# A change to a kernel

A Trainium2 kernel in Tile. Each change is traced through the code before it is run; then its result is given, and at the end why.

## The inputs

From the reference program:

~~~python
D_MODEL = 1024
BATCH = 1
SEQ = 256
DEPTH = 1
D_POOL = D_MODEL // 2
POOL_WINDOWS = (2, 4, 8, 16)
N_POOL_GROUPS = len(POOL_WINDOWS)
POOL_GROUP_DIM = D_POOL // N_POOL_GROUPS
V_HEAD_DIM = 64
N_HEADS = (D_MODEL // 2) // V_HEAD_DIM
D_ATTN = N_HEADS * V_HEAD_DIM
D_MIX = D_POOL + D_ATTN
QK_NOPE_DIM = 64
QK_ROPE_DIM = 32
QK_DIM = QK_NOPE_DIM + QK_ROPE_DIM
Q_LORA_RANK = D_MODEL // 4
KV_LORA_RANK = D_MODEL // 8
ROPE_THETA = 10000.0
Q_BLOCK = 128
D_IN_PROJ = D_POOL + Q_LORA_RANK + KV_LORA_RANK + QK_ROPE_DIM
N_EXPERTS = 32
TOP_K = 4
D_EXPERT = D_MODEL
SWIGLU_ALPHA = 1.702
SWIGLU_LIMIT = 7.0
MOE_BLOCK = 128
RMS_EPS = 1e-6
HEAD_DIM = 64
N_HEADS_2 = D_MODEL // HEAD_DIM
ML_HEADS = N_HEADS_2 // 4
FOX_HEADS = (N_HEADS_2 - ML_HEADS) // 2
MOBA_HEADS = N_HEADS_2 - ML_HEADS - FOX_HEADS
FOX_W = FOX_HEADS * HEAD_DIM
ML_W = ML_HEADS * HEAD_DIM
MOBA_W = MOBA_HEADS * HEAD_DIM
ML_CHUNK = 64
ML_CONV = 4
MOBA_BLOCK = 256
MOBA_TOPK = 3
ALIBI_MAX = 8.0
def setup_inputs(seed=0):
    out = dict(first_inputs(seed))
    for name, value in second_inputs(seed + 1).items():
        if name != "x":
            out[name + "_2"] = value
    return out
def setup_inputs(seed=0):
    import zlib
    import numpy as np
    out = dict(_drawn_inputs(seed))
    spreads = {}
    factors = {'b_gate_up': 8.0,
     'b_down': 8.0,
     'b_ada_2': 5.238,
     'norm1_g_2': 8.0,
     'norm2_g_2': 8.0,
     'fox_f_bias_2': 8.0,
     'fox_q_g_2': 8.0,
     'fox_k_g_2': 8.0,
     'ml_conv_b_2': 64.0,
     'ml_i_bias_2': 64.0,
     'ml_f_bias_2': 8.0,
     'ml_h_g_2': 53.041,
     'moba_q_g_2': 8.0,
     'moba_k_g_2': 8.0}
    for name, (base, spread) in spreads.items():
        noise = np.random.default_rng([zlib.crc32(name.encode()), seed]).standard_normal(out[name].shape)
        drawn = base * np.exp(spread * noise) if base else spread * noise
        out[name] = __import__('jax').numpy.asarray(drawn.astype(out[name].dtype))
    for name, factor in factors.items():
        out[name] = (out[name] * factor).astype(out[name].dtype)
    return out
~~~

## The kernel

This version passes the check below. Parts that the changes do not touch are left out, as marked.

~~~python
import math
from contextlib import contextmanager
import numpy as np
import concourse.bass as bass
import concourse.tile as tile
from concourse import mybir
from concourse._compat import with_exitstack
F32 = mybir.dt.float32
F32R = mybir.dt.float32r
BF = mybir.dt.bfloat16
I32 = mybir.dt.int32
U32 = mybir.dt.uint32
AF = mybir.ActivationFunctionType
OP = mybir.AluOpType
AX = mybir.AxisListType
PSUM = bass.MemoryType.PSUM
P = 128
T = 256
NT = 2
D = 1024
KD = 8
# ... lines 22 to 24 left out
NH = 8
FOX, ML, MOBA = 6, 4, 6
FF = 2816
EPS = 1e-6
# ... lines 29 to 31 left out
RING = 9
BIG = 4
RING_W = 2048
# ... lines 35 to 43 left out
def pack(inputs):
    arrays = {k: np.ascontiguousarray(v) for k, v in inputs.items()}
    cols = []
    for name, n in VECS:
        v = arrays.pop(name).reshape(-1)
        if v.size == 64:
            v = np.concatenate([v, v])
        cols.append(v.reshape(n, P).T)
    arrays["vecs"] = np.ascontiguousarray(np.concatenate(cols, axis=1))
# ... lines 53 to 60 stand in the diff
        self.dbg = dbg or {}
        self.const = ctx.enter_context(tc.tile_pool(name="const", bufs=1))
        self.ringp = ctx.enter_context(tc.tile_pool(name="ring", bufs=RING))
        self.depth = RING
        self.ps = ctx.enter_context(tc.tile_pool(name="ps", bufs=4, space=PSUM))
# ... lines 66 to 83 left out
    def nm(self, s):
        self.uid += 1
        return f"{s}_{self.uid}"
    def tl(self, pool, shape, tag, bufs=1, dt=F32):
        return pool.tile(shape, dt, name=self.nm(tag), tag=tag, bufs=bufs)
    def acc(self):
        return self.ps.tile([P, 512], F32, name=self.nm("acc"), tag="acc", bufs=4)
    def tr(self):
        return self.ps.tile([P, 512], F32, name=self.nm("tr"), tag="tr", bufs=4)
    def plan(self, key, src, shape):
        self.loads.append((key, src, shape))
    def pump(self):
        while self.issued < len(self.loads) and self.issued < self.released + self.depth:
            key, src, shape = self.loads[self.issued]
# ... lines 98 to 124 left out
    def chunk(self, key):
        return self.tiles[key]
    def free(self, n=1):
        self.released += n
        self.pump()
# ... lines 130 to 133 left out
    def vcol(self, name, i=0, n=1):
        o = COLS[name] + i
        return self.vt[:, o:o + n]
    def mm(self, out, l, r, start, stop):
        self.nc.tensor.matmul(out, lhsT=l, rhs=r, start=start, stop=stop, skip_group_check=True)
    def mm3(self, out, l, r, start, stop):
        self.mm(out, l[0], r[0], start, False)
        self.mm(out, l[1], r[0], False, False)
        self.mm(out, l[0], r[1], False, stop)
    def split(self, w, pin=False, pool=None, gain=None):
        nc = self.nc
        n = 1
        for d in w.shape[1:]:
            n *= d
        if pool is None:
            t = self.ringp.tile([P, RING_W], F32R, name=self.nm("wp"), tag="w", bufs=RING)
            hi, lo = t[:, :n], t[:, RING_W // 2:RING_W // 2 + n]
        else:
            hi, lo = (self.tl(pool, [P, 1024], t, 3, F32R)[:, :n] for t in ("wh", "wl"))
        if len(w.shape) == 3:
            hi, lo = (t.rearrange("p (a b) -> p a b", a=w.shape[1]) for t in (hi, lo))
        ins = []
        if gain is None:
            ins.append(nc.scalar.copy(hi, w))
            ins.append(nc.vector.tensor_tensor(lo, w, hi, op=OP.subtract))
        else:
            for i in range(w.shape[1]):
                ins.append(nc.scalar.activation(hi[:, i], w[:, i], AF.Copy, scale=gain[:, i:i + 1]))
                ins.append(nc.vector.scalar_tensor_tensor(lo[:, i], w[:, i], gain[:, i:i + 1], hi[:, i], op0=OP.mult,
                                                          op1=OP.subtract))
        if pin:
            for i in ins:
                self.tc.keep_in_program_order(i)
        return hi, lo
    def rsqrt_act(self, pool, v, tag, n=1):
# ... lines 169 to 171 left out
        nc.scalar.activation(r, v, AF.Ln, bias=self.eps, scale=1.0)
        nc.scalar.activation(r, r, AF.Exp, bias=0.0, scale=-0.5)
        nc.vector.tensor_scalar(v, v, EPS, None, op0=OP.add)
        if n == 1:
            nc.vector.scalar_tensor_tensor(t, r, v, r, op0=OP.mult, op1=OP.mult)
        else:
            nc.vector.tensor_tensor(t, r, r, op=OP.mult)
# ... lines 179 to 189 stand in the diff
            if n == 1:
                nc.vector.scalar_tensor_tensor(t, y, v, y, op0=OP.mult, op1=OP.mult)
            else:
                nc.vector.tensor_tensor(t, y, y, op=OP.mult)
                nc.vector.tensor_tensor(t, t, v, op=OP.mult)
            nc.vector.scalar_tensor_tensor(y, t, (3.0, 12.0, 768.0)[i], y, op0=OP.subtract, op1=OP.mult)
        return y
    def meansq(self, dst, src, n, scratch):
        self.nc.scalar.activation(scratch, src, AF.Square, bias=0.0, scale=1.0 / math.sqrt(n), accum_out=dst)
    def rows_T(self, src, nk, k0, tt, hi, lo):
        nc = self.nc
        for g in range(0, nk, 4):
# ... lines 202 to 208 left out
    def plan_loads(self):
        a = self.a
        w = a["w_in"].rearrange("l (k p) n -> p (l k) n", p=P)
        for k in range(0, KD, 4):
            self.plan(("w_r", k), w[:, k:k + 4, 512:928], [P, 4, 416])
        self.plan("bias", a["b_gate_up"].rearrange("l e n -> (l e) n"), [96, 2048])
        for k in range(0, KD, 4):
            self.plan(("w_u", k), w[:, k:k + 4, 0:512], [P, 4, 512])
        self.plan("w_q_b", a["w_q_b"].rearrange("l (k p) n -> p (l k) n", p=P), [P, 2, 768])
        self.plan("w_kv_b", a["w_kv_b"].rearrange("l p n -> p (l n)"), [P, 1024])
        self.plan("w_pool", a["w_pool"].rearrange("l g c d -> c (l g) d"), [P, 4, P])
        wo = a["w_out"].rearrange("l (k p) n -> p (l k) n", p=P)
        for k in range(0, KD, 2):
            self.plan(("w_out", k), wo[:, k:k + 2, :], [P, 2, 1024])
# ... lines 223 to 230 stand in the diff
        wg = a["w_gate_up"].rearrange("l e (k p) n -> p (l e) k n", p=P)
        wd = a["w_down"].rearrange("l e (k p) n -> p (l e) k n", p=P)
        for e in range(E):
            for k in range(KD):
                self.plan(("gu", e, k), wg[:, e, k, :], [P, 2048])
            for k in range(0, KD, 2):
                self.plan(("dn", e, k), wd[:, e, k:k + 2, :], [P, 2, 1024])
        w = a["w_in_2"].rearrange("l (k p) n -> p (l k) n", p=P)
        off = {"fq": (0, 384), "fk": (384, 384), "fv": (768, 390), "mqk": (1158, 512), "mv": (1670, 256),
               "mo": (1926, 264), "bq": (2190, 384), "bk": (2574, 384), "bv": (2958, 384)}
        for g in PROJ:
# ... lines 242 to 253 stand in the diff
            self.plan(("fg", b), w[:, :, b * 256:(b + 1) * 256], [P, KD, 256])
            self.plan(("fu", b), w[:, :, FF + b * 256:FF + (b + 1) * 256], [P, KD, 256])
            self.plan(("fd", b), wd[:, 2 * b:2 * b + 2, :], [P, 2, 1024])
    def constants(self):
        nc, a, c = self.nc, self.a, self.const
        self.eps = c.tile([P, 1], F32, name="eps")
        nc.vector.memset(self.eps, EPS)
        self.table(6)
        self.x = c.tile([P, NT, D], F32, name="x")
        xs = a["x"].rearrange("b (t p) d -> p (b t) d", p=P)
        for tt in range(NT):
            nc.sync.dma_start(self.x[:, tt, :], xs[:, tt, :])
# ... lines 266 to 271 left out
        self.ident = c.tile([P, P], F32, name="ident")
        nc.gpsimd.memset(self.ident, 1.0)
        nc.gpsimd.affine_select(self.ident, self.ident, pattern=[[1, P]], compare_op=OP.is_equal, fill=0.0, base=0,
                                channel_multiplier=-1)
    def constants2(self):
        nc, a, c = self.nc, self.a, self.const
        self.dist = ji = c.tile([P, T], F32, name="ji")
        nc.gpsimd.iota(ji, pattern=[[1, T]], base=0, channel_multiplier=-1, allow_small_or_imprecise_dtypes=True)
# ... lines 280 to 282 left out
        nc.vector.tensor_scalar(self.tri, ji[:, :P], 0.0, None, op0=OP.is_ge)
        self.stri = c.tile([P, P], F32, name="stri")
        nc.vector.tensor_scalar(self.stri, ji[:, :P], 0.0, None, op0=OP.is_gt)
        self.ones = c.tile([P, P], F32, name="ones")
        nc.vector.memset(self.ones, 1.0)
# ... lines 288 to 293 stand in the diff
        nc.gpsimd.iota(self.iota_c, pattern=[[1, CAP]], base=1, channel_multiplier=0, allow_small_or_imprecise_dtypes=True)
    def rope_tables(self, hp):
        g = self.nc.gpsimd
# ... lines 297 to 300 left out
        for i in range(16):
            g.tensor_scalar(ang[:, :, i], pf, float(np.float32(10000.0) ** np.float32(-i / 16.0)), None, op0=OP.mult)
        k = self.tl(hp, [P, NT, 16], "kk")
        t = self.tl(hp, [P, NT, 16], "kt")
# ... lines 305 to 344 left out
    def attention(self, pool, n, scores, bias_of, val, scale, finish, bank, between=None):
        nc = self.nc
        for h in range(0, n, 2):
            s = self.tl(pool, [P, 2, 384], "s", 2)
            m = self.tl(pool, [P, 4], "m", 3)
            r = self.tl(pool, [P, 2, 2], "sm", 3)
            t = self.tl(pool, [P, 2, 384], "pt", 2)
            for i in range(2):
                p = bank()
                scores(h + i, p)
                b = bias_of(h + i)
                nc.vector.tensor_tensor_reduce(out=s[:, i, :P], in0=p[:, :P], in1=b[:, P:], scale=scale, scalar=-3.0e38,
                                               op0=OP.add, op1=OP.max, accum_out=m[:, 2 * i:2 * i + 1])
                nc.vector.tensor_tensor_reduce(out=s[:, i, P:], in0=p[:, P:384], in1=b, scale=scale, scalar=-3.0e38,
                                               op0=OP.add, op1=OP.max, accum_out=m[:, 2 * i + 1:2 * i + 2])
                nc.vector.tensor_scalar(m[:, 2 * i:2 * i + 2], m[:, 2 * i:2 * i + 2], -1.0, None, op0=OP.mult)
                for a, b, j in ((0, P, 0), (P, 384, 1)):
                    nc.scalar.activation(s[:, i, a:b], s[:, i, a:b], AF.Exp, bias=m[:, 2 * i + j:2 * i + j + 1], scale=1.0,
                                         accum_out=r[:, j, i:i + 1])
            for i in range(2):
                p = self.tr()
                for j in range(3):
                    nc.tensor.transpose(p[:, j * P:(j + 1) * P], s[:, i, j * P:(j + 1) * P], self.ident)
                nc.scalar.copy(t[:, i, :], p[:, :384])
            nc.vector.reciprocal(r, r)
            p = self.tr()
            for i in range(2):
                v0, v1 = val(h + i, 0), val(h + i, 1)
                o = i * 64
                self.mm(p[:, o:o + 64], t[:, i, 0:P], v0, i == 0, True)
                self.mm(p[:, P + o:P + o + 64], t[:, i, P:2 * P], v0, False, False)
                self.mm(p[:, P + o:P + o + 64], t[:, i, 2 * P:], v1, False, True)
            if between:
                between()
            finish(h, p[:, :T].rearrange("p (t h d) -> p t h d", t=2, h=2), r[:, :, :, None].to_broadcast([P, 2, 2, 64]))
    def head(self):
        nc, c = self.nc, self.const
        tl = self.tl
        with self.tc.tile_pool(name="hp", bufs=1, reuse_waits="tile") as hp:
            scr = tl(hp, [P, D], "scr", 1, BF)
            Hh = self.big([P, KD, T], F32R)
            Hl = self.big([P, KD, T], F32R)
            ms = tl(hp, [P, NT], "msa")
            ET = mybir.EngineType
            ga = lambda k: self.vcol("g_attn_norm", k, 2)
            wr = lambda k: self.split(self.chunk(("w_r", k - k % 4))[:, k % 4:k % 4 + 2, :], pool=hp, gain=ga(k))
            with self.ordered(ET.Activation, ET.DVE):
# ... lines 392 to 394 left out
                ws = [wr(0), wr(2), wr(4)]
# ... lines 396 to 416 left out
            ms = tl(hp, [P, NT, 2], "msq")
# ... lines 418 to 435 left out
            qT = self.big([96, NH, T])
            kT = self.big([96, NH, T])
# ... lines 438 to 473 left out
            def scores(h, p):
# ... lines 475 to 480 left out
            def wout(k0, gain):
                for n in range(2):
                    ps = [self.acc(), self.acc()]
                    for k in range(k0, k0 + 4, 2):
                        w = self.chunk(("w_out", k))[:, :, n * 512:(n + 1) * 512]
                        w = self.split(w, False, hp, self.vcol(gain, k - k0, 2))
                        for tt in range(NT):
                            for j in range(2):
                                l = (Mh[:, k + j, tt * P:(tt + 1) * P], Ml[:, k + j, tt * P:(tt + 1) * P])
                                self.mm3(ps[tt], l, (w[0][:, j], w[1][:, j]), k + j == k0, k + j == k0 + 3)
                        if n:
                            self.free()
# ... lines 493 to 495 left out
                    yield
            def fill():
                yield from self.pool_out(hp, u, Mh, Ml, scr)
                yield from wout(0, "g_out_pool")
# ... lines 500 to 506 stand in the diff
            ms = tl(hp, [P, NT], "mso")
            for tt in range(NT):
                self.meansq(ms[:, tt:tt + 1], ya[:, tt, :], 512, scr[:, 0:512])
            r = self.rsqrt_act(hp, ms, "o", NT)
# ... lines 511 to 514 left out
            for _ in wout(4, "g_out_attn"):
                pass
            self.dump("x1", self.x)
    def pool_setup(self, hp):
        nc, tl, a = self.nc, self.tl, self.a
# ... lines 520 to 522 left out
        self.bp = bp = tl(hp, [1, 512], "bp")
# ... lines 524 to 540 left out
        nc, tl = self.nc, self.tl
# ... lines 542 to 550 left out
        for tt in range(NT):
            nc.scalar.activation(u[:, tt, :], pu[tt], AF.Copy, scale=rx[:, tt:tt + 1])
        return u
    def pool_out(self, hp, u, Mh, Ml, scr):
        nc, tl, mg = self.nc, self.tl, self.mg
# ... lines 556 to 569 left out
        for tt in range(NT):
# ... lines 571 to 573 left out
        ms = tl(hp, [P, NT], "msp")
        for tt in range(NT):
            self.meansq(ms[:, tt:tt + 1], yp[tt], 512, scr[:, 512:1024])
        r = self.rsqrt_act(hp, ms, "p", NT)
        for tt in range(NT):
            yps = tl(hp, [P, 512], "ht", 2)
            nc.vector.tensor_scalar(yps, yp[tt], r[:, tt:tt + 1], -0.5, op0=OP.mult, op1=OP.mult)
            self.rows_T(yps, 4, 0, tt, Mh, Ml)
        yield
    def ada_setup(self):
        nc, c = self.nc, self.const
        self.cs = c.tile([P, KD], F32, name="cs")
        v = self.vcol("c_2", 0, KD)
        nc.scalar.activation(self.cs, v, AF.Exp, bias=0.0, scale=-1.0)
        nc.vector.tensor_scalar(self.cs, self.cs, 1.0, None, op0=OP.add)
        nc.vector.reciprocal(self.cs, self.cs)
# ... lines 590 to 627 stand in the diff
        nc.vector.scalar_tensor_tensor(self.A1, self.mod[:, 8:16], 1.0, self.vcol("norm1_g_2", 0, KD), op0=OP.add,
                                       op1=OP.mult)
        self.qg = c.tile([P, 2], F32, name="qg")
        for i, n in enumerate(("fox", "moba")):
            nc.vector.scalar_tensor_tensor(self.qg[:, i:i + 1], self.vcol(n + "_q_g_2"), 0.125 * RS * RS,
                                           self.vcol(n + "_k_g_2"), op0=OP.mult, op1=OP.mult)
    def rowbc(self, dst, colsl, scale=1.0):
        nc = self.nc
        for n in range(2):
            p = self.tr()
            for j in range(4):
                k = n * 4 + j
                self.mm(p[:, j * P:(j + 1) * P], colsl[:, k:k + 1].to_broadcast([P, P]), self.ident, True, True)
            nc.scalar.activation(dst[:, n * 512:(n + 1) * 512], p, AF.Copy, scale=scale)
    def route(self, mp):
        nc, c, tl = self.nc, self.const, self.tl
# ... lines 644 to 649 left out
        pc, rs = [], []
        for tt in range(NT):
# ... lines 652 to 657 left out
            scr = tl(mp, [P, D], "gc", 1, BF)
            ms = tl(mp, [P, 1], "msf", 2)
# ... lines 660 to 663 left out
        for tt in range(NT):
# ... lines 665 to 673 left out
        for tt in range(NT):
# ... lines 675 to 685 left out
        for tt in range(NT):
# ... lines 687 to 694 left out
        for tt in range(NT):
            nc.vector.tensor_tensor(self.hl[:, tt, :], pc[tt], self.hh[:, tt, :], op=OP.subtract)
        for tt in range(NT):
# ... lines 698 to 707 left out
        for tt in range(NT):
# ... lines 709 to 732 left out
    def moe(self):
        nc, c, tl = self.nc, self.const, self.tl
        self.deepen(RING + BIG)
        with self.tc.tile_pool(name="mp", bufs=1, reuse_waits="tile") as mp:
# ... lines 737 to 776 left out
            def gate_up(e):
                g, i = divmod(e, GRP)
                pg, pu = self.acc(), self.acc()
                for k in range(KD):
                    w = self.chunk(("gu", e, k))
                    for d, o in ((pg, 0), (pu, 1024)):
                        for s in range(2):
                            nc.tensor.matmul(d[64 * s:64 * s + 64, :], lhsT=xg[g][:, k, i * CAP:(i + 1) * CAP],
                                             rhs=w[:, o + s * 512:o + (s + 1) * 512], start=k == 0, stop=False,
                                             skip_group_check=True)
                    self.free()
                for d, o in ((pg, 0), (pu, 1024)):
                    for s in range(2):
                        nc.tensor.matmul(d[64 * s:64 * s + 64, :], lhsT=self.selb[:, e:e + 1].to_broadcast([96, CAP]),
                                         rhs=self.bb[:, o + s * 512:o + (s + 1) * 512], start=False, stop=True,
                                         skip_group_check=True)
                pend[e] = self.swiglu(mp, pg, pu)
            def down(e):
# ... lines 795 to 801 left out
                for k in range(KD):
                    w = self.chunk(("dn", e, k - k % 2))
                    for s in range(2):
                        nc.tensor.matmul(pd[64 * s:64 * s + 64, :], lhsT=aT[:, k % 4, (k // 4) * 64:(k // 4) * 64 + 64],
                                         rhs=w[:, k % 2, s * 512:(s + 1) * 512], start=k == 0, stop=k == KD - 1,
                                         skip_group_check=True)
# ... lines 808 to 839 left out
            for e in range(E):
# ... lines 841 to 852 left out
                    scat_T(e // GRP + 1)
                if e == 2:
                    b_down()
# ... lines 856 to 861 stand in the diff
        nc = self.nc
        gc = mp.tile([P, 512], F32, name=self.nm("gc"), tag="gc", bufs=1)
        sg = mp.tile([P, 512], F32, name=self.nm("sg"), tag="sg", bufs=1)
        uc = mp.tile([P, 512], F32, name=self.nm("uc"), tag="uc", bufs=1)
        nc.vector.tensor_scalar(gc, pg, 7.0, None, op0=OP.min)
        nc.scalar.activation(sg, gc, AF.Tanh, scale=0.851)
# ... lines 868 to 871 left out
    def overflow(self, mp):
# ... lines 873 to 911 left out
        with tc.If(m > CAP):
            hT = self.tl(mp, [P, KD, T], "xg", 2)
            for tt in range(NT):
                h = self.tl(mp, [P, D], "Pg", 1)
                nc.vector.tensor_tensor(h, self.hh[:, tt, :], self.hl[:, tt, :], op=OP.add)
                for g in range(0, KD, 4):
                    p = self.tr()
                    for j in range(4):
                        nc.tensor.transpose(p[:, j * P:(j + 1) * P], h[:, (g + j) * P:(g + j + 1) * P], self.ident)
                    nc.vector.tensor_tensor(hT[:, g:g + 4, tt * P:(tt + 1) * P], p.rearrange("p (a b) -> p a b", a=4),
                                            self.vcol("g_ffn_norm", g, 4)[:, :, None].to_broadcast([P, 4, P]), op=OP.mult)
            self.hT2 = hT
            with tc.For_i(0, E, 1) as e:
# ... lines 925 to 949 stand in the diff
                        nc.scalar.activation(t[:, j, :], p[:, j * P:(j + 1) * P], AF.Identity,
                                             bias=sh[:, g + j:g + j + 1], scale=A[:, g + j:g + j + 1])
                    else:
                        nc.vector.tensor_scalar(t[:, j, :], p[:, j * P:(j + 1) * P], A[:, g + j:g + j + 1],
                                                sh[:, g + j:g + j + 1], op0=OP.mult, op1=OP.add)
                dh, dl = (d[:, g:g + 4, tt * P:(tt + 1) * P] for d in (Xh, Xl))
# ... lines 956 to 971 stand in the diff
            Xh = self.big([P, KD, T], F32R)
            Xl = self.big([P, KD, T], F32R)
# ... lines 974 to 1006 stand in the diff
                                        r[:, tt * FOX:(tt + 1) * FOX, None].to_broadcast([P, FOX, 64]), op=OP.mult)
                q = self.tr()
                for j in range(3):
                    nc.tensor.transpose(q[:, j * P:(j + 1) * P], sq[:, tt, j * P:(j + 1) * P], self.ident)
                qv = q[:, :384].rearrange("p (a b) -> p a b", a=3)
                if gain is None:
# ... lines 1013 to 1019 stand in the diff
            p = self.tr()
            for tt in range(NT):
                nc.tensor.transpose(p[:, tt * P:(tt + 1) * P], y[:, tt, :], self.ident)
            if gain is not None:
                t = tl([P, T], "yt", 2)
                nc.vector.tensor_scalar(t, p[:, :T], gain, None, op0=OP.mult)
            else:
                t = p[:, :T]
            nc.scalar.copy(Yh[:, k, :], t)
            nc.vector.tensor_tensor(Yl[:, k, :], t, Yh[:, k, :], op=OP.subtract)
# ... lines 1030 to 1032 left out
        fv = tl([P, NT, 384], "v")
        mo = tl([P, NT, 256], "mo")
# ... lines 1035 to 1073 left out
        sel = lambda i: self.ident[0:10, i:i + 1].to_broadcast([10, P])
        def qkmm(p, qT, kT, pr, b, last):
            q, k = qT[b:b + 64, pr], kT[b:b + 64, pr]
            self.mm(p[:, 0:P], q[:, 0:P], k[:, 0:P], True, last)
            self.mm(p[:, P:384], q[:, P:T], k, False, last)
        def add_row(p, i, start):
            self.mm(p[:, 0:P], sel(i), rT[:, 0:P], start, True)
            self.mm(p[:, P:384], sel(i), rT, False, True)
        def fin(k0):
            def f(h, p, r):
                y = tl([P, NT, P], "yp", 2)
# ... lines 1085 to 1105 stand in the diff
                            k = 4 * h + 2 * q + kk
                            lh, ll = (t[:, kk, c * P:(c + 1) * P] for t in s)
# ... lines 1108 to 1115 stand in the diff
            for c in range(4):
                y = qk[:, c, :]
                nc.vector.tensor_scalar(y, xc[:, c, 0:T], self.vcol("ml_conv_w_2", c), self.vcol("ml_conv_b_2", c),
                                        op0=OP.mult, op1=OP.add)
                for j in range(1, 4):
                    nc.vector.scalar_tensor_tensor(y, xc[:, c, j:j + T], self.vcol("ml_conv_w_2", 4 * j + c), y,
                                                   op0=OP.mult, op1=OP.add)
# ... lines 1123 to 1133 stand in the diff
            for h in range(ML):
                p = self.tr()
                add_row(p, 6 + h, True)
                s = tl([P, 384], "s", 2)
                g = gm[:, h, :]
                nc.vector.tensor_tensor_reduce(out=s[:, :P], in0=p[:, :P], in1=self.mask[:, P:], scale=1.0, scalar=0.0,
                                               op0=OP.add, op1=OP.max, accum_out=g[:, 0:1])
                nc.vector.tensor_tensor_reduce(out=s[:, P:], in0=p[:, P:384], in1=self.mask, scale=1.0, scalar=0.0,
# ... lines 1142 to 1149 left out
                self.mm(p[:, P:384], qk[b:b + 64, h // 2, P:T], qk[b:b + 64, 2 + h // 2, :], True, True)
# ... lines 1151 to 1153 left out
                p = self.tr()
                for j in range(3):
                    nc.tensor.transpose(p[:, j * P:(j + 1) * P], s[:, j * P:(j + 1) * P], self.ident)
                t = tl([P, 384], "pt", 2)
                nc.scalar.copy(t, p[:, :384])
                p = self.tr()
                v0, v1 = mv[:, 0, h * 64:(h + 1) * 64], mv[:, 1, h * 64:(h + 1) * 64]
# ... lines 1161 to 1167 stand in the diff
            nc.scalar.activation(em, em, AF.Exp, bias=0.0, scale=-1.0)
            nc.vector.scalar_tensor_tensor(den, den, -1.0, den, op0=OP.mult, op1=OP.max)
            nc.vector.tensor_tensor(den, den, em, op=OP.max)
# ... lines 1171 to 1177 left out
            r = self.rsqrt(bp, msn.rearrange("p h t -> p (h t)"), ML * NT, "n", 1.0 / 64)
            f = tl([P, ML, NT], "f")
            nc.vector.scalar_tensor_tensor(f, r.rearrange("p (h t) -> p h t", t=2), 0.5 * RS, den, op0=OP.mult,
# ... lines 1181 to 1236 stand in the diff
        nb = FF // 256
        act = {}
        def up(b):
            ps = [self.tr(), self.tr()]
            for i, key in enumerate((("fg", b), ("fu", b))):
                w = self.chunk(key)
                for q in range(2):
                    wh, wl = self.split(w[:, 4 * q:4 * q + 4, :])
                    for j in range(2):
                        o = ps[j][:, i * T:(i + 1) * T]
                        for kk in range(4):
# ... lines 1248 to 1253 left out
            al = self.tl(bp, [P, 2, T], ("qT0", "kT0")[b % 2], 1, F32R)
# ... lines 1255 to 1263 left out
        def down(b):
            w = self.chunk(("fd", b))
            ah, al = act.pop(b)
            ws = []
# ... lines 1268 to 1281 left out
        for tt in range(NT):
# ... lines 1283 to 1319 left out
~~~

## The check

Each version is built for the chip and then run in the instruction-level simulator with its race detector on. The run must end, and the outputs must be finite and agree with the reference within bounds. A version can fail by a data race, a semaphore race, a deadlock, NaN or inf, wrong values, a read of memory that it has not written, or a refusal by the build. The simulator fills memory that was never written with NaN and refuses most reads of bytes that still belong to an earlier tile. Tile gives a tile its slot at its first write; tiles of one tag take their slots in the order in which the code first writes them, while other ready work may be reordered; a deadlock over slots is found when the kernel is built. The race detector takes semaphore waits and drains, with what follows from them, as order. Queue order serves between TensorE's matmuls and transposes, except in the row-tile case below; on another engine it does not order a compute instruction's write after an earlier compute instruction's read, whatever the distance. It also counts as data races, when nothing orders them, two engines on one PSUM bank and 32-partition quadrant, reads included; two matmuls from different row tiles of one tiling mode into one bank and quadrant; and two Pool instructions in which different Q7 cores both read or both write the same 16 partitions, the cores being counted from each operand's start partition. A wait on an engine's compute instruction covers its earlier compute instructions. Most reads of SBUF or PSUM bytes last written under another tensor's name are refused, padding included.

## Change 1, to the kernel above

~~~diff
--- before.py
+++ after.py
@@ -53,8 +53,13 @@
     arrays["rowv"] = np.concatenate([arrays.pop(name).reshape(1, -1) for name in ROWS], axis=1)
     return arrays
 RS = -1.0 / 8192
-PROJ = ("fv", "mo", "fq", "fk", 6, "mqk", "mv", 4, "bq", "bk", "bv", 6)
+PROJ = ("fv0", 6, "fv1", 2, "mo0", "mo1", "fq0", "fq1", "fk0", "fk1", "mqk0", 2, "mqk1", 1, "mv0", 1, "mv1",
+        "bq0", "bq1", "bk0", "bk1", "bv0", "bv1")
+ADA = [(0, 2048, k, 1) for k in range(8)] + [(2048, 2048, k, 1) for k in range(8)] + [
+    (4096, 1024, k, 2) for k in range(0, 8, 2)] + [(5120, 1024, k, 2) for k in range(0, 8, 2)]
 ADA_EARLY = 8
+PIN = False
+NADA = 5
 class Net:
     def __init__(self, ctx, tc, a, out, dbg=None):
         self.tc, self.nc, self.a, self.out = tc, tc.nc, a, out
@@ -179,11 +184,12 @@
             nc.vector.tensor_tensor(t, t, v, op=OP.mult)
         nc.vector.scalar_tensor_tensor(t, t, 3.0, r, op0=OP.subtract, op1=OP.mult)
         return t
-    def rsqrt(self, pool, v, n, tag, scale=1.0):
+    def rsqrt(self, pool, v, n, tag, scale=1.0, eps=True):
         nc = self.nc
         y = self.tl(pool, [P, n], "rs" + tag, 2)
         t = self.tl(pool, [P, n], "rt" + tag, 2)
-        nc.vector.tensor_scalar(v, v, scale, EPS, op0=OP.mult, op1=OP.add)
+        if eps:
+            nc.vector.tensor_scalar(v, v, scale, EPS, op0=OP.mult, op1=OP.add)
         nc.vector.tensor_scalar(t.bitcast(I32), v.bitcast(I32), 1, None, op0=OP.arith_shift_right)
         nc.vector.tensor_scalar(y.bitcast(I32), t.bitcast(I32), -1.0, 1597463007.0, op0=OP.mult, op1=OP.add)
         for i in range(3):
@@ -223,8 +229,8 @@
         wa = a["w_ada_2"].rearrange("l (k p) n -> p (l k) n", p=P)
         def ada(n):
             for i in range(self.adap_n, self.adap_n + n):
-                g, k = divmod(i, KD)
-                self.plan(("ada", g, k), wa[:, k, g * 2048:(g + 1) * 2048], [P, 2048])
+                o, m, k, j = ADA[i]
+                self.plan(("ada", i), wa[:, k:k + j, o:o + m], [P, j, m])
             self.adap_n += n
         self.adap_n = 0
         ada(ADA_EARLY)
@@ -242,12 +248,13 @@
             if isinstance(g, int):
                 ada(g)
                 continue
-            o, n = off[g]
-            for h in range(2):
-                self.plan((g, h), w[:, 4 * h:4 * h + 4, o:o + n], [P, 4, n])
+            o, n = off[g[:-1]]
+            h = int(g[-1])
+            self.plan((g[:-1], h), w[:, 4 * h:4 * h + 4, o:o + n], [P, 4, n])
         w = a["w_out_2"].rearrange("l (k p) n -> p (l k) n", p=P)
         for k in range(0, KD, 2):
             self.plan(("wo2", k), w[:, k:k + 2, :], [P, 2, 1024])
+        ada(4)
         w = a["w_gate_up_2"].rearrange("l (k p) n -> p (l k) n", p=P)
         wd = a["w_down_2"].rearrange("l (k p) n -> p (l k) n", p=P)
         for b in range(FF // 256):
@@ -288,6 +295,7 @@
         self.mask = c.tile([P, T], F32, name="mask")
         nc.vector.memset(self.mask[:, :P], 0.0)
         nc.vector.tensor_scalar(self.mask[:, P:], ji[:, :P], 0.0, NEG, op0=OP.is_gt, op1=OP.mult)
+        nc.vector.tensor_scalar(ji, ji, -float(P), None, op0=OP.add)
         self.iota_e = c.tile([P, E], F32, name="iota_e")
         nc.gpsimd.iota(self.iota_e, pattern=[[1, E]], base=0, channel_multiplier=0, allow_small_or_imprecise_dtypes=True)
         self.iota_c = c.tile([P, CAP], F32, name="iota_c")
@@ -500,7 +508,7 @@
             f = fill()
             def between():
                 next(f)
-                self.ada_step(hp, 2)
+                self.ada_step(2)
             self.attention(hp, NH, scores, lambda h: self.mask, lambda h, kt: v[:, kt, h, :], 96.0 ** -0.5, finish,
                            self.acc, between)
             self.deepen(RING + 2)
@@ -590,38 +598,39 @@
         nc.vector.tensor_tensor(self.cs, self.cs, v, op=OP.mult)
         self.mod = c.tile([P, 48], F32, name="mod")
         self.mr = c.tile([P, 512], F32, name="mr")
-        self.adap = {}
         self.adan = 0
-    def ada_step(self, pool, n):
-        for _ in range(n):
-            self.ada(pool, *divmod(self.adan, KD))
-            self.adan += 1
-    def ada(self, pool, g, k):
-        nc = self.nc
-        if k == 0:
-            self.adap[g] = self.tr()
-        p = self.adap[g]
-        w = self.chunk(("ada", g, k))
-        for j in range(4):
-            i = nc.tensor.matmul(p[32 * j:32 * j + 32, :], lhsT=self.cs[:, k:k + 1].to_broadcast([P, 32]),
-                                 rhs=w[:, j * 512:(j + 1) * 512], start=k == 0, stop=k == KD - 1, skip_group_check=True,
-                                 tile_position=(0, 32 * j))
-            if j == 0:
-                self.tc.keep_in_program_order(i)
-        self.free()
-        if k == KD - 1:
-            nc.scalar.copy(self.mr, p)
-    def ada_finish(self, g):
-        nc = self.nc
+    def ada_step(self, n):
+        nc = self.nc
+        for i in range(self.adan, self.adan + n):
+            o, m, k, nk = ADA[i]
+            if k == 0:
+                self.adap = self.tr()
+            w = self.chunk(("ada", i))
+            for kk in range(k, k + nk):
+                for j in range(m // 512):
+                    ins = nc.tensor.matmul(self.adap[32 * j:32 * j + 32, :], lhsT=self.cs[:, kk:kk + 1].to_broadcast([P, 32]),
+                                           rhs=w[:, kk - k, j * 512:(j + 1) * 512], start=kk == 0, stop=kk == KD - 1,
+                                           skip_group_check=True, tile_position=(0, 32 * j))
+                    if kk == k and j == 0:
+                        self.tc.keep_in_program_order(ins)
+            self.free()
+            if k + nk == KD:
+                nc.scalar.copy(self.mr[:m // 16], self.adap[:m // 16])
+        self.adan += n
+    def ada_finish(self, o, m):
+        nc = self.nc
+        n = m // 512
         p = self.tr()
         for i in range(4):
-            nc.tensor.transpose(p[:, i * P:(i + 1) * P], self.mr[:, i * P:(i + 1) * P], self.ident)
-        nc.vector.tensor_tensor(self.mod[:, 16 * g:16 * g + 16].rearrange("p (j i) -> p i j", i=4),
-                                p.rearrange("p (i j x) -> p i j x", i=4, j=4)[:, :, :, 0],
-                                self.vcol("b_ada_2", 16 * g, 16).rearrange("p (j i) -> p i j", i=4), op=OP.add)
+            nc.tensor.transpose(p[:, i * 32 * n:(i + 1) * 32 * n], self.mr[:32 * n, i * P:(i + 1) * P],
+                                self.ident[:32 * n, :32 * n])
+        c = o // P
+        nc.vector.tensor_tensor(self.mod[:, c:c + 4 * n].rearrange("p (j i) -> p i j", i=4),
+                                p[:, :P * n].rearrange("p (i j x) -> p i j x", i=4, j=n)[:, :, :, 0],
+                                self.vcol("b_ada_2", c, 4 * n).rearrange("p (j i) -> p i j", i=4), op=OP.add)
     def late_constants(self):
         nc, c = self.nc, self.const
-        self.ada_finish(0)
+        self.ada_finish(0, 2048)
         self.gF = c.tile([P, D], F32, name="gF")
         nc.gpsimd.dma_start(self.gF, self.a["g_final"].rearrange("(o n) -> o n", o=1).to_broadcast([P, D]))
         self.A1 = c.tile([P, KD], F32, name="A1")
@@ -856,6 +865,8 @@
                 if e == 19:
                     scatter(e)
                     self.overflow(mp)
+            w = self.chunk(("fv", 0))
+            self.pre = [self.split(w[:, 2 * q:2 * q + 2, :], True) for q in range(2)]
             scatter(E - 1)
             self.dump("x2", self.x)
     def swiglu(self, mp, pg, pu):
@@ -925,25 +936,17 @@
                 n = nc.values_load(self.cnt[0:1, bass.ds(e, 1)], min_val=0, max_val=T)
                 with tc.If(n > CAP):
                     expert(e)
-    def norm_rows(self, bp, tag):
-        nc = self.nc
-        out = []
-        for tt in range(NT):
-            scr = self.tl(bp, [P, D], "ht", 2, BF)
-            ms = self.tl(bp, [P, 1], "ms" + tag, 2)
-            self.meansq(ms, self.x[:, tt, :], D, scr)
-            out.append(self.rsqrt(bp, ms, 1, tag))
-        return out
-    def modulate(self, bp, Xh, Xl, A, sh, tag):
-        nc = self.nc
-        rs = self.norm_rows(bp, tag)
-        for tt in range(NT):
-            xn = self.tl(bp, [P, D], "q4", 3)
-            nc.vector.tensor_scalar(xn, self.x[:, tt, :], rs[tt], RS, op0=OP.mult, op1=OP.mult)
-            for g in range(0, KD, 4):
+    def scaled_rows(self, dst, src, r):
+        nc = self.nc
+        nc.scalar.activation(dst[:, :512], src[:, :512], AF.Copy, scale=r)
+        nc.vector.tensor_scalar(dst[:, 512:], src[:, 512:], r, None, op0=OP.mult)
+    def modulate(self, bp, xn, Xh, Xl, A, sh):
+        nc = self.nc
+        for g in range(0, KD, 4):
+            for tt in range(NT):
                 p = self.tr()
                 for j in range(4):
-                    nc.tensor.transpose(p[:, j * P:(j + 1) * P], xn[:, (g + j) * P:(g + j + 1) * P], self.ident)
+                    nc.tensor.transpose(p[:, j * P:(j + 1) * P], xn[tt][:, (g + j) * P:(g + j + 1) * P], self.ident)
                 t = self.tl(bp, [P, 4, P], "ht", 2)
                 for j in range(4):
                     if j % 2:
@@ -956,16 +959,37 @@
                 nc.scalar.copy(dh, t)
                 nc.vector.tensor_tensor(dl, t, dh, op=OP.subtract)
     def block2(self):
-        nc, x = self.nc, self.x
+        nc, x, tl = self.nc, self.x, self.tl
+        ET = mybir.EngineType
         with self.tc.tile_pool(name="bp", bufs=1, reuse_waits="tile") as bp:
-            rs = self.norm_rows(bp, "z")
-            for tt in range(NT):
-                nc.vector.tensor_scalar(rs[tt], rs[tt], RS, None, op0=OP.mult)
-                nc.vector.scalar_tensor_tensor(x[:, tt, :], x[:, tt, :], rs[tt], self.gF, op0=OP.mult, op1=OP.mult)
+            scr = tl(bp, [P, D], "scr", 1, BF)
+            y = [tl(bp, [P, D], "q4", 3) for tt in range(NT)]
+            s = [tl(bp, [P, 4], "sz", 2) for tt in range(NT)]
+            v = [tl(bp, [P, 2], "vz", 2) for tt in range(NT)]
+            for tt in range(NT):
+                for h in range(2):
+                    sl = slice(h * 512, (h + 1) * 512)
+                    nc.vector.tensor_tensor(y[tt][:, sl], x[:, tt, sl], self.gF[:, sl], op=OP.mult)
+                    self.meansq(s[tt][:, h:h + 1], x[:, tt, sl], D, scr[:, sl])
+                    self.meansq(s[tt][:, 2 + h:3 + h], y[tt][:, sl], D, scr[:, sl])
+            r1 = []
+            for tt in range(NT):
+                nc.vector.tensor_tensor(v[tt], s[tt].rearrange("p (a b) -> p a b", a=2)[:, :, 0],
+                                        s[tt].rearrange("p (a b) -> p a b", a=2)[:, :, 1], op=OP.add)
+                nc.vector.tensor_scalar(v[tt][:, 0:1], v[tt][:, 0:1], EPS, None, op0=OP.add)
+                nc.vector.scalar_tensor_tensor(v[tt][:, 1:2], v[tt][:, 0:1], EPS, v[tt][:, 1:2], op0=OP.mult, op1=OP.add)
+                r = self.rsqrt(bp, v[tt], 2, "z", eps=False)
+                nc.vector.tensor_scalar(r, r, RS, None, op0=OP.mult)
+                self.scaled_rows(y[tt], y[tt], r[:, 1:2])
+                r1.append(r)
+            for tt in range(NT):
+                nc.gpsimd.tensor_scalar(x[:, tt, :], x[:, tt, :], r1[tt][:, 0:1], None, op0=OP.mult)
+                nc.gpsimd.tensor_tensor(x[:, tt, :], x[:, tt, :], self.gF, op=OP.mult)
             self.dump("xf", x)
             Xh = self.big([P, KD, T], F32R)
             Xl = self.big([P, KD, T], F32R)
-            self.modulate(bp, Xh, Xl, self.A1, self.mod[:, 0:8], "m")
+            self.ada_step(NADA)
+            self.modulate(bp, y, Xh, Xl, self.A1, self.mod[:, 0:8])
             g2 = self.tl(bp, [P, D], "g2")
             self.mixer(bp, Xh, Xl, g2)
             self.dump("x3", x)
@@ -974,33 +998,55 @@
             A2 = self.tl(bp, [P, KD], "A2")
             nc.vector.scalar_tensor_tensor(A2, self.mod[:, 32:40], 1.0, self.vcol("norm2_g_2", 0, KD), op0=OP.add,
                                            op1=OP.mult)
-            self.modulate(bp, Xh, Xl, A2, self.mod[:, 24:32], "w")
+            scr = tl(bp, [P, D], "scr", 1, BF)
+            xn = []
+            for tt in range(NT):
+                s = tl(bp, [P, 2], "vz", 2)
+                v = tl(bp, [P, 1], "sz", 2)
+                for h in range(2):
+                    self.meansq(s[:, h:h + 1], x[:, tt, h * 512:(h + 1) * 512], D, scr[:, :512])
+                nc.vector.scalar_tensor_tensor(v, s[:, 0:1], EPS, s[:, 1:2], op0=OP.add, op1=OP.add)
+                r = self.rsqrt(bp, v, 1, "w", eps=False)
+                nc.vector.tensor_scalar(r, r, RS, None, op0=OP.mult)
+                xn.append(tl(bp, [P, D], "q4", 3))
+                self.scaled_rows(xn[tt], x[:, tt, :], r)
+            self.ada_step(4)
+            self.modulate(bp, xn, Xh, Xl, A2, self.mod[:, 24:32])
+            self.ada_finish(5120, 1024)
+            self.rowbc(g2, self.mod[:, 40:48], 0.5)
             self.ffn(bp, Xh, Xl, g2)
     def mixer(self, bp, Xh, Xl, g2):
         nc, x = self.nc, self.x
         def tl(shape, tag, bufs=1, dt=F32):
             return self.tl(bp, shape, tag, bufs, dt)
-        def xs(name, n):
-            p = [self.acc(), self.acc()]
+        def proj(name, n, p):
             for h in range(2):
                 w = self.chunk((name, h))
                 for q in range(2):
-                    s = self.split(w[:, 2 * q:2 * q + 2, :])
+                    s = self.pre.pop(0) if self.pre else self.split(w[:, 2 * q:2 * q + 2, :], PIN)
                     for kk in range(2):
                         k = 4 * h + 2 * q + kk
                         for tt in range(NT):
                             l = (Xh[:, k, tt * P:(tt + 1) * P], Xl[:, k, tt * P:(tt + 1) * P])
                             self.mm3(p[tt][:, :n], l, (s[0][:, kk, :], s[1][:, kk, :]), k == 0, k == KD - 1)
-                self.free()
+                    if q:
+                        self.free()
+                    yield
+        def xs(name, n):
+            p = [self.acc(), self.acc()]
+            for _ in proj(name, n, p):
+                pass
             return p
-        def heads_T(p, name, gain):
+        def take(gen, n):
+            for _ in range(n):
+                next(gen, None)
+        def heads_T(p, out, gain):
             ms = tl([P, 2 * FOX], "ms", 2)
             sq = tl([P, NT, 384], "sq")
             for tt in range(NT):
                 nc.scalar.activation(sq[:, tt, :], p[tt][:, :384], AF.Square, bias=0.0)
             nc.vector.tensor_reduce(out=ms, in_=sq.rearrange("p t (h d) -> p (t h) d", d=64), axis=AX.X, op=OP.add)
             r = self.rsqrt(bp, ms, 2 * FOX, "h", 1.0 / 64)
-            out = tl([P, 3, T], name)
             for tt in range(NT):
                 nc.vector.tensor_tensor(sq[:, tt, :].rearrange("p (h d) -> p h d", d=64),
                                         p[tt][:, :384].rearrange("p (h d) -> p h d", d=64),
@@ -1013,7 +1059,6 @@
                     nc.scalar.copy(out[:, :, tt * P:(tt + 1) * P], qv)
                 else:
                     nc.scalar.activation(out[:, :, tt * P:(tt + 1) * P], qv, AF.Copy, scale=gain)
-            return out
         Yh = self.big([P, KD, T], F32R)
         Yl = self.big([P, KD, T], F32R)
         def to_Y(k, y, gain=None):
@@ -1085,21 +1130,24 @@
                 nc.vector.tensor_tensor(y.rearrange("p t (h d) -> p t h d", h=2), p, r, op=OP.mult)
                 to_Y(k0 + h // 2, y)
             return f
-        def fox():
-            qT = heads_T(xs("fq", 384), "qT0", self.qg[:, 0:1])
-            kT = heads_T(xs("fk", 384), "kT0", None)
+        qT0, kT0, qT1, kT1 = (tl([P, 3, T], n) for n in ("qT0", "kT0", "qT1", "kT1"))
+        mv = tl([P, NT, 256], "mv")
+        bv = self.ringp.tile([P, RING_W], F32, name=self.nm("bv"), tag="w", bufs=RING)
+        bv = bv[:, :NT * 384].rearrange("p (a b) -> p a b", a=NT)
+        al = tl([P, MOBA, T], "al")
+        qk = tl([P, 4, T], "q4", 3)
+        def fox(between):
             def scores(h, p):
-                qkmm(p, qT, kT, h // 2, (h % 2) * 64, False)
+                qkmm(p, qT0, kT0, h // 2, (h % 2) * 64, False)
                 add_row(p, h, False)
-            self.attention(bp, FOX, scores, lambda h: self.mask, lambda h, kt: fv[:, kt, h * 64:(h + 1) * 64], 1.0, fin(0), self.tr,
-                           lambda: self.ada_step(bp, 2))
-        qk = tl([P, 4, T], "q4", 3)
+            self.attention(bp, FOX, scores, lambda h: self.mask, lambda h, kt: fv[:, kt, h * 64:(h + 1) * 64], 1.0, fin(0),
+                           self.tr, between)
         def conv():
             accs = [self.acc(), self.acc()]
             for h in range(2):
                 w = self.chunk(("mqk", h))
                 for q in range(2):
-                    s = self.split(w[:, 2 * q:2 * q + 2, :])
+                    s = self.split(w[:, 2 * q:2 * q + 2, :], PIN)
                     for c in range(4):
                         o = accs[c // 2][:, (c % 2) * T:(c % 2 + 1) * T]
                         for kk in range(2):
@@ -1108,8 +1156,10 @@
                             self.mm(o, lh, Xh[:, k, :], k == 0 and c % 2 == 0, False)
                             self.mm(o, lh, Xl[:, k, :], False, False)
                             self.mm(o, ll, Xh[:, k, :], False, k == KD - 1)
-                self.free()
-            xc = tl([P, 4, 4 + T], "al")
+                    if q:
+                        self.free()
+                    yield
+            xc = tl([P, 4, 4 + T], "xc")
             nc.gpsimd.memset(xc[:, :, 0:3], 0.0)
             for c in range(2):
                 nc.scalar.copy(xc[:, 2 * c:2 * c + 2, 3:3 + T], accs[c].rearrange("p (a b) -> p a b", a=2))
@@ -1123,11 +1173,7 @@
                 th = tl([P, T], "yt", 2)
                 nc.scalar.activation(th, y, AF.Tanh, scale=0.5)
                 nc.vector.scalar_tensor_tensor(y, th, 1.0, y, op0=OP.add, op1=OP.mult)
-        def mlstm():
-            p = xs("mv", 256)
-            mv = tl([P, NT, 256], "mv")
-            for tt in range(NT):
-                nc.scalar.copy(mv[:, tt, :], p[tt][:, :256])
+        def mlstm(between):
             num = tl([P, NT, ML, 64], "num")
             den = tl([P, ML, NT], "den")
             gm = tl([P, ML, NT], "gm")
@@ -1161,7 +1207,7 @@
                 self.mm(p[:, 0:64], t[:, 0:P], v0, True, True)
                 self.mm(p[:, 64:128], t[:, P:2 * P], v0, True, False)
                 self.mm(p[:, 64:128], t[:, 2 * P:], v1, False, True)
-                self.ada_step(bp, 1)
+                between()
                 nc.scalar.copy(num[:, :, h, :], p[:, 0:P].rearrange("p (a b) -> p a b", a=2))
             em = tl([P, ML, NT], "em")
             nc.vector.tensor_tensor(em, gm, cum[:, :, 6:10].rearrange("p t h -> p h t"), op=OP.add)
@@ -1181,56 +1227,80 @@
                                            op1=OP.mult)
             nc.vector.tensor_tensor(num, num, f.rearrange("p h t -> p t h")[:, :, :, None].to_broadcast([P, NT, ML, 64]),
                                     op=OP.mult)
-            y = tl([P, NT, 256], "mv")
+            y = mv
             nc.vector.scalar_tensor_tensor(y, mo, 1.0, num.rearrange("p t h d -> p t (h d)"), op0=OP.add, op1=OP.mult)
             for k in range(2):
                 to_Y(3 + k, y[:, :, k * P:(k + 1) * P], self.vcol("ml_h_g_2", k))
-        def moba():
-            qT = heads_T(xs("bq", 384), "qT1", self.qg[:, 1:2])
-            kT = heads_T(xs("bk", 384), "kT1", None)
-            p = xs("bv", 384)
-            bv = self.ringp.tile([P, RING_W], F32, name=self.nm("bv"), tag="w", bufs=RING)
-            bv = bv[:, :NT * 384].rearrange("p (a b) -> p a b", a=NT)
+        def moba(between):
+            self.attention(bp, MOBA, lambda h, p: qkmm(p, qT1, kT1, h // 2, (h % 2) * 64, True), lambda h: al[:, h, :],
+                           lambda h, kt: bv[:, kt, h * 64:(h + 1) * 64], 1.0, fin(5), self.tr, between)
+        def fill1():
+            yield from conv()
+            p = [self.acc(), self.acc()]
+            yield from proj("mv", 256, p)
+            for tt in range(NT):
+                nc.scalar.copy(mv[:, tt, :], p[tt][:, :256])
+        def fill2():
+            for name, dst, gain in (("bq", qT1, self.qg[:, 1:2]), ("bk", kT1, None)):
+                p = [self.acc(), self.acc()]
+                yield from proj(name, 384, p)
+                heads_T(p, dst, gain)
+            p = [self.acc(), self.acc()]
+            yield from proj("bv", 384, p)
             for tt in range(NT):
                 nc.scalar.copy(bv[:, tt, :], p[tt][:, :384])
-            al = tl([P, MOBA, T], "al")
-            jd = tl([P, T], "yt", 2)
-            self.tc.keep_in_program_order(nc.vector.tensor_scalar(jd, self.dist, -float(P), None, op0=OP.add))
-            for h in range(MOBA):
-                nc.vector.scalar_tensor_tensor(al[:, h, :], jd, 2.0 ** (-8.0 * (h + 1) / MOBA), self.mask,
-                                               op0=OP.mult, op1=OP.add)
-            self.attention(bp, MOBA, lambda h, p: qkmm(p, qT, kT, h // 2, (h % 2) * 64, True), lambda h: al[:, h, :],
-                           lambda h, kt: bv[:, kt, h * 64:(h + 1) * 64], 1.0, fin(5), self.tr,
-                           lambda: self.ada_step(bp, 2))
+        def slopes(n):
+            for h in range(n, n + 2):
+                i = nc.vector.scalar_tensor_tensor(al[:, h, :], self.dist, 2.0 ** (-8.0 * (h + 1) / MOBA), self.mask,
+                                                   op0=OP.mult, op1=OP.add)
+                self.tc.keep_in_program_order(i)
+        def wo():
+            po = [[self.acc(), self.acc()], [self.acc(), self.acc()]]
+            for i in range(0, KD, 2):
+                ws = []
+                for k in range(i, i + 2):
+                    w = self.chunk(("wo2", i))[:, k % 2, :]
+                    nc.gpsimd.tensor_tensor(w, w, g1, op=OP.mult)
+                    ws.append(self.split(w, PIN))
+                for tt in range(NT):
+                    for n in range(2):
+                        for k in range(i, i + 2):
+                            l = (Yh[:, k, tt * P:(tt + 1) * P], Yl[:, k, tt * P:(tt + 1) * P])
+                            self.mm3(po[tt][n], l, [t[:, n * 512:(n + 1) * 512] for t in ws[k - i]], k == 0, k == KD - 1)
+                self.free()
+                yield
+            for tt in range(NT):
+                for n in range(2):
+                    d = self.x[:, tt, n * 512:(n + 1) * 512]
+                    nc.vector.tensor_tensor(d, po[tt][n], d, op=OP.add)
         p_fv()
+        self.ada_step(2 * KD - self.adan)
         p_mo()
+        g1 = tl([P, D], "q4", 3)
+        self.ada_finish(2048, 2048)
+        self.rowbc(g1, self.mod[:, 16:24])
         gates()
-        fox()
-        conv()
-        mlstm()
-        g1 = tl([P, D], "q4", 3)
-        self.ada_finish(1)
-        self.rowbc(g1, self.mod[:, 16:24])
-        moba()
-        self.ada_finish(2)
-        self.rowbc(g2, self.mod[:, 40:48], 0.5)
-        po = [[self.acc(), self.acc()], [self.acc(), self.acc()]]
-        for i in range(0, KD, 2):
-            ws = []
-            for k in range(i, i + 2):
-                w = self.chunk(("wo2", i))[:, k % 2, :]
-                nc.gpsimd.tensor_tensor(w, w, g1, op=OP.mult)
-                ws.append(self.split(w))
-            for tt in range(NT):
-                for n in range(2):
-                    for k in range(i, i + 2):
-                        l = (Yh[:, k, tt * P:(tt + 1) * P], Yl[:, k, tt * P:(tt + 1) * P])
-                        self.mm3(po[tt][n], l, [t[:, n * 512:(n + 1) * 512] for t in ws[k - i]], k == 0, k == KD - 1)
-            self.free()
-        for tt in range(NT):
-            for n in range(2):
-                d = self.x[:, tt, n * 512:(n + 1) * 512]
-                nc.vector.tensor_tensor(d, po[tt][n], d, op=OP.add)
+        heads_T(xs("fq", 384), qT0, self.qg[:, 0:1])
+        heads_T(xs("fk", 384), kT0, None)
+        f1, f2 = fill1(), fill2()
+        step = iter(range(100))
+        def b1():
+            take(f1, 3)
+            if self.adan < 20:
+                self.ada_step(min(2, 20 - self.adan))
+        def b2():
+            n = next(step)
+            if n < 3:
+                slopes(2 * n)
+            take(f2, 3)
+        fox(b1)
+        take(f1, 9)
+        mlstm(b2)
+        take(f2, 20)
+        f3 = wo()
+        self.ada_finish(4096, 1024)
+        moba(lambda: take(f3, 1))
+        take(f3, 9)
     def ffn(self, bp, Xh, Xl, g2):
         nc = self.nc
         po = [[self.acc(), self.acc()], [self.acc(), self.acc()]]
~~~

### Trace

1. The diff in order.
   - PROJ and ADA: load order, with ada chunks as `(o, m, k, j)`. PIN is False, NADA is 5.
   - rsqrt: optional eps step.
   - plan_loads: ada keyed by index, projections planned per half, `ada(4)` after wo2.
   - constants2: `ji` loses 128 in place.
   - ada_step and ada_finish: rewritten over `adap` (tag tr), `mr`, `mod`.
   - moe: `self.pre` takes two "w" ring tiles.
   - scaled_rows, modulate, block2: tags scr, sz, vz, q4, rsz, rsw; Pool writes x.
   - mixer: projections become generators, `bv`, `al`, `qk`, `mv` and qT/kT are named early, `xc` gets its own tag, wo runs inside moba.

2. Ada counts. ADA has 8+8+4+4 = 24 entries. Planned: 8 early, 6+2+2+1+1 = 12 in PROJ, then 4, which is 24. Consumed: head calls `between` four times by 2, giving 8; block2 takes 5, giving 13; `2 * KD - self.adan` is 3, giving 16; b1 takes 2 and 2, giving 20; the last call takes 4, giving 24. No index runs past the plan.

3. Does consumption stray from plan order so that a key is not yet issued? The plan is fv0, a8..a13, fv1, a14, a15. Reads go a8..a12, fv0, fv1, a13, a14, a15. At fv1, index 7, six are released, so a depth of 2 is enough. Later: mqk0, a16, a17, mqk1, a18, mv0, a19, mv1. mqk1, index 3, is read after one release, so depth 3 is needed. `free` only counts, so the number of outstanding loads stays at depth. The depth value in this phase lies in left-out lines; wo's two simultaneous splits in the old code already required room beyond depth.

4. Ring slots. `pre` holds two slots from the end of moe until the first projection. fv0 has no reader after the two splits. `bv` gets its slot at its first copy, at the end of fill2, and stays through moba, so wo now needs `bv` plus two splits beside the loads; the old code needed two splits there. In moe the depth was raised to 13 and the line that lowers it is left out. The old code's first split followed moe with no depth change visible in block2 before it, and loads already issued cannot be withdrawn, so the lowering has to lie earlier or in left-out helpers. A slot shortage remains possible but no printed line shows one.

5. ada_step values. For m = 2048, j runs 0..3 onto partitions 0, 32, 64, 96 and `mr[:128]` is copied. For m = 1024, j is 0..1, nk is 2, kk runs 0..7 over four entries, start at kk 0 and stop at 7, and `mr[:64]` is copied. All use row tile 0 and different column quadrants, so no row-tile conflict arises.

6. ada_finish. With n = 2, `mr[:64, i*P:(i+1)*P]` transposes to p[:, i*64:(i+1)*64]. The view of 256 columns as 4, 2, 32 picks x = 0. Column c+4j+i matches feature o+512j+128i. c is 0, 16, 32, 40, covering 48. g1 reads 16:24 after finish(2048); A2 reads 32:40 after finish(4096); sh reads 24:32; g2 reads 40:48 after finish(5120). `mr` is rewritten only after each finish in code order. Every slice has its writer first.

7. block2 arithmetic. s columns are x halves 0,1 and y halves 2,3, with scale 1/sqrt(1024). The sum of strided columns 0,2 and 1,3 gives v = [mean x², mean y²]. Then v0 += EPS and v1 = v0·EPS + v1. With xf = y/sqrt(v0), the second norm is y/sqrt(mean y² + EPS·v0), the value formed. The steps give factors -2, -8, -512, so -8192, and RS undoes it. The second place has (s0 + EPS) + s1, also right.

8. Engines and tiles there. Pool multiplies x by a [P,1] SBUF scalar and by gF, all SBUF, which is legal. x is read by ACT and DVE before these writes; Tile tracks that across engines. scaled_rows works in place on disjoint halves of y. rsz has two buffers and r1 keeps two. q4 has three: y0 and y1 end in modulate, then g1 and qk, later xn0 and xn1. No fourth lives at once.

9. `ji`: tri, stri and mask read it before the subtraction. slopes then uses `self.dist`, equal to the old jd. Calls n = 0, 1, 2 fill al heads 0..5 in mlstm, before moba. mlstm has four heads, so all three happen. `xc` no longer shares al's tag, so early al writes do not wait on it.

10. Generators. fill1 has 4 conv yields, 4 mv yields and an end: nine nexts, and fox gives 3×3. conv's tail that writes qk runs at the fifth, and mv is copied at the ninth; take(f1, 9) covers a rest. fill2 has 12 yields; mlstm gives 12 and take(f2, 20) finishes bv. qT1, kT1, bv are written before moba. `y = mv` overwrites only after the last head's matmuls, with tracked dependences.

11. Does wo read Y before it is written? Steps run at h = 0, 2, 4 before finish. Step 0 reads k 0,1 from fox. Step 1 reads 2 (fox) and 3 (mlstm). Step 2 reads 4 (mlstm) and 5, written by finish(0) two calls earlier. Step 3, k 6,7, runs after moba. The line `take(f3, 9)` closes it.

12. PSUM. wo takes four acc banks; fill2's are already read out, and moba uses tr. adap for group 1 holds one tr across modulate and p_fv; group 2 holds one in fox beside p, leaving two. In mlstm, fill2 holds two acc; which bank the left-out score lines use is not shown, and two acc remain either way.

13. Space. xc adds 4 × 260 × 4 = 4160 bytes and scr 2048; the total cannot be formed from printed lines.

14. Forecast: no fault follows from the printed lines. The riskiest new access is wo's read of Yh at k = 5 inside moba, closed by finish(0) preceding the h = 4 call. What is left is a slot deadlock in the ring over bv and pre, or lack of space, both resting on unseen lines. A pass is expected.

Verdict before the run: it passes the check (chance of passing: 75 in 100).

### Result

The version passed the check.

## Why change 1 passed

A near version was refused by the build:

~~~text
AssertionError: In a pool, same tags must have the same bufs, align_bytes and offset, but bufs 2 != 4 or align_bytes 32 != 32 or offset None != None for ht
  line 1371, in build: n.block2()
  line 992, in block2: self.modulate(bp, [r[0] for r in r1], Xh, Xl, self.A1, self.mod[:, 0:8])
  line 950, in modulate: t = self.tl(bp, [P, 4, P], "ht", 2)
  line 93, in tl: return pool.tile(shape, dt, name=self.nm(tag), tag=tag, bufs=bufs)
~~~

From that version to this one:

~~~diff
--- before.py
+++ after.py
@@ -981,14 +981,14 @@
                 r = self.rsqrt(bp, v[tt], 2, "z", eps=False)
                 nc.vector.tensor_scalar(r, r, RS, None, op0=OP.mult)
-                xn = tl(bp, [P, D], "ht", 4)
-                self.scaled_rows(xn, y[tt], r[:, 1:2])
-                r1.append((xn, r))
-            for tt in range(NT):
-                nc.gpsimd.tensor_scalar(x[:, tt, :], y[tt], r1[tt][1][:, 0:1], None, op0=OP.mult)
+                self.scaled_rows(y[tt], y[tt], r[:, 1:2])
+                r1.append(r)
+            for tt in range(NT):
+                nc.gpsimd.tensor_scalar(x[:, tt, :], x[:, tt, :], r1[tt][:, 0:1], None, op0=OP.mult)
+                nc.gpsimd.tensor_tensor(x[:, tt, :], x[:, tt, :], self.gF, op=OP.mult)
             self.dump("xf", x)
             Xh = self.big([P, KD, T], F32R)
             Xl = self.big([P, KD, T], F32R)
             self.ada_step(NADA)
-            self.modulate(bp, [r[0] for r in r1], Xh, Xl, self.A1, self.mod[:, 0:8])
+            self.modulate(bp, y, Xh, Xl, self.A1, self.mod[:, 0:8])
             g2 = self.tl(bp, [P, D], "g2")
             self.mixer(bp, Xh, Xl, g2)
~~~

The riskiest place against the near run is how block2 holds its normalised rows. The near version asked for `xn = tl(bp, [P, D], "ht", 4)`, while `modulate` asks the same pool `bp` for `"ht", 2`. The build refused the second request: "bufs 2 != 4 ... for ht". The rule, from the message, is that tiles of one tag in one pool must have the same bufs.

This version makes no such tile. `self.scaled_rows(y[tt], y[tt], r[:, 1:2])` scales `y` in place. `y` has tag `"q4"` with bufs 3, as `g1`, `qk` and the later rows do. So `modulate` meets only bufs 2 for `ht`.

Working in place changes what `y` holds: it no longer equals x times gF. The near version's Pool line read `y[tt]` for `x`. Here `x` is rebuilt from itself, by `r1[tt][:, 0:1]` and then by `self.gF`, so the residual does not receive the second norm's scale. Three slots suffice for `q4`: `y` is finished in `modulate`, `g1` takes the third slot, and `qk` can take a released one. The overlap of `wo` with moba is also sound, because k = 5 is written by the first head pair and read at h = 4.

On a chip. No chip run of this version is shown, and a pass in the simulator leaves that open.

The trace in hindsight. The forecast was right. Steps 7, 8 and 11 carry it: the norm factors multiply to -8192, `q4` never needs a fourth live tile, and k = 5 is written before wo reads it. Step 8 counted live `q4` tiles but never compared the bufs of requests sharing a tag, and no step examined `ht`, where the near version was refused. Steps 3, 4, 12 and 13 rested partly on left-out lines: ring depth, the lowering in moe, the score banks and the space total. The pass settles for this build that the ring with `bv` and `pre` does not deadlock and that the space fits.

To carry over. When a change gives a tile an existing tag or another buffer count, compare the bufs of every request for that tag in the same pool, helper functions included. When a tile is then scaled in place to avoid a new one, check that no later line still needs its old value.
